# A change to a kernel

A Trainium2 kernel in Tile. Each change is traced through the code before it is run; then its result is given, and at the end why.

## The inputs

From the reference program:

~~~python
D_MODEL = 1024
BATCH = 1
SEQ = 512
DEPTH = 1
HEAD_DIM = 64
DIFF_HEADS = 4
DIFF_QK = 2 * HEAD_DIM
DIFF_V = 2 * HEAD_DIM
DIFF_WIDTH = DIFF_HEADS * DIFF_V
SWA_Q_HEADS = 8
SWA_KV_HEADS = 2
SWA_GROUP = SWA_Q_HEADS // SWA_KV_HEADS
SWA_WIDTH = SWA_Q_HEADS * HEAD_DIM
WINDOW = 128
BLOCK = 128
MIX_WIDTH = DIFF_WIDTH + SWA_WIDTH
N_ATT_HEADS = SWA_Q_HEADS + DIFF_HEADS
COL_DQ = DIFF_HEADS * DIFF_QK
COL_DK = DIFF_HEADS * DIFF_QK
COL_DV = DIFF_HEADS * DIFF_V
COL_SQ = SWA_Q_HEADS * HEAD_DIM
COL_SK = SWA_KV_HEADS * HEAD_DIM
COL_SV = SWA_KV_HEADS * HEAD_DIM
IN_WIDTH = COL_DQ + COL_DK + COL_DV + COL_SQ + COL_SK + COL_SV
SPLITS = (COL_DQ, COL_DQ + COL_DK, COL_DQ + COL_DK + COL_DV, COL_DQ + COL_DK + COL_DV + COL_SQ, COL_DQ + COL_DK + COL_DV + COL_SQ + COL_SK)
PEER_HEADS = 8
N_KEYS = 128
N_EXPERTS = N_KEYS * N_KEYS
PEER_QUERY = 256
PEER_HALF = PEER_QUERY // 2
PEER_TOPK = 16
PEER_CHUNK = 128
LN_EPS = 1e-5
DEEPNORM_ALPHA = (2 * DEPTH) ** 0.25
def setup_inputs(seed: int = 0) -> dict:
    key = jax.random.key(seed)
    ks = jax.random.split(key, 20)
    f32 = jnp.float32
    def nrm(k, shape, s):
        return jax.random.normal(k, shape, f32) * s
    col = jnp.arange(IN_WIDTH)
    is_v = ((col >= SPLITS[1]) & (col < SPLITS[2])) | (col >= SPLITS[4])
    col_scale = jnp.where(is_v, DEEPNORM_BETA, 1.0).astype(f32)
    L, D = DEPTH, D_MODEL
    return {
        "x": nrm(ks[0], (BATCH, SEQ, D), 1.0),
        "c": nrm(ks[1], (BATCH, D), 1.0),
        "w_ada": nrm(ks[2], (L, D, 6 * D), D ** -0.5),
        "b_ada": nrm(ks[3], (L, 6 * D), 0.01),
        "w_in": nrm(ks[4], (L, D, IN_WIDTH), D ** -0.5) * col_scale,
        "lambda_q1": nrm(ks[5], (L, HEAD_DIM), 0.1),
        "lambda_k1": nrm(ks[6], (L, HEAD_DIM), 0.1),
        "lambda_q2": nrm(ks[7], (L, HEAD_DIM), 0.1),
        "lambda_k2": nrm(ks[8], (L, HEAD_DIM), 0.1),
        "subln_g": 1.0 + nrm(ks[9], (L, DIFF_V), 0.02),
        "sinks": nrm(ks[10], (L, SWA_Q_HEADS), 0.5),
        "w_out": nrm(ks[11], (L, MIX_WIDTH, D), MIX_WIDTH ** -0.5 * DEEPNORM_BETA),
        "ln1_g": 1.0 + nrm(ks[12], (L, D), 0.02),
        "ln1_b": nrm(ks[13], (L, D), 0.02),
        "w_pq": nrm(ks[14], (L, D, PEER_HEADS * PEER_QUERY), D ** -0.5),
        "sub_keys": nrm(ks[15], (L, PEER_HEADS, 2, N_KEYS, PEER_HALF), PEER_HALF ** -0.5),
        "u_tab": nrm(ks[16], (L, N_EXPERTS, D), D ** -0.5 * DEEPNORM_BETA),
        "v_tab": nrm(ks[17], (L, N_EXPERTS, D), DEEPNORM_BETA),
        "ln2_g": 1.0 + nrm(ks[18], (L, D), 0.02),
        "ln2_b": nrm(ks[19], (L, D), 0.02),
    }
def setup_inputs(seed=0):
    import zlib
    import numpy as np
    out = dict(_drawn_inputs(seed))
    spreads = {}
    factors = {'b_ada': 4.283,
     'lambda_q1': 8.0,
     'lambda_k1': 3.389,
     'lambda_q2': 4.881,
     'lambda_k2': 6.329,
     'subln_g': 7.271,
     'sinks': 5.878,
     'ln2_g': 2.909,
     'ln2_b': 2.842}
    for name, (base, spread) in spreads.items():
        noise = np.random.default_rng([zlib.crc32(name.encode()), seed]).standard_normal(out[name].shape)
        drawn = base * np.exp(spread * noise) if base else spread * noise
        out[name] = __import__('jax').numpy.asarray(drawn.astype(out[name].dtype))
    for name, factor in factors.items():
        out[name] = (out[name] * factor).astype(out[name].dtype)
    return out
~~~

## The kernel

This version passes the check below. Parts that the changes do not touch are left out, as marked.

~~~python
import math
from contextlib import ExitStack
import numpy as np
import concourse.bass as bass
import concourse.tile as tile
from concourse import mybir
from concourse.masks import make_identity
from concourse._compat import with_exitstack
F32 = mybir.dt.float32
F32R = mybir.dt.float32r
BF = mybir.dt.bfloat16
I32 = mybir.dt.int32
U32 = mybir.dt.uint32
AF = mybir.ActivationFunctionType
OP = mybir.AluOpType
AX = mybir.AxisListType
P = 128
D = 1024
S = 512
NT = S // P
KB = D // P
H = 8
K16 = 16
NKEY = 128
R = 64
ROUNDS = 4
X0 = ROUNDS * R
TD = S - X0
FT = TD // P
TG = 16
NTG = TD // TG
EPS = 1e-5
ALPHA = 2.0 ** 0.25
LAM0 = 0.8 - 0.6 * math.exp(-0.0)
LOWEST = -3.0e38
NB = 24
GB = 8
NS = 32
GRATE = 1.25
LAST = 6
LAG = 2
GBUF = 6
RA = 6.0
RB = 5.4
RC = 2.6
@with_exitstack
def layer(ctx: ExitStack, tc: tile.TileContext, A, out, dbg=None):
    nc = tc.nc
    dma = nc.sync.dma_start
    dbg = dbg or {}
    const = ctx.enter_context(tc.tile_pool(name="const", bufs=1))
    stream = ctx.enter_context(tc.tile_pool(name="stream", bufs=1))
    hpool = ctx.enter_context(tc.tile_pool(name="hpool", bufs=1))
    dram = ctx.enter_context(tc.tile_pool(name="dram", bufs=1, space=bass.MemoryType.DRAM))
    ident = const.tile([P, P], F32, name="ident")
    make_identity(nc, ident)
    iota = const.tile([P, P], F32, name="iota")
    mhalf = const.tile([P, 1], F32, name="mhalf")
    nc.vector.memset(mhalf, -0.5)
    modc = const.tile([P, 48], F32, name="modc")
    bada = const.tile([P, 48], F32, name="bada")
    x1_d = [dram.tile([P, D], F32, name=f"x1_d{t}") for t in range(NT)]
    h2_d = [dram.tile([P, D], F32, name=f"h2_d{t}") for t in range(2)]
    g2_d = dram.tile([1, D], F32, name="g2_d")
    a_d = [dram.tile([P, TD], F32, name=f"a_d{e}") for e in range(NS)]
    g_d = dram.tile([NTG, P, NKEY, TG], F32, name="g_d")
    pace = [None]
    def paced(ins):
        if pace[0] is not None:
            tc.add_manual_dep(ins.ins, pace[0].ins.name,
                              mybir.DependencyInfo(mybir.DependencyClass.NoSync, mybir.DependencyReason.DATA),
                              reason="spread over the blocks")
    def split(src, shape, eng_hi=None):
        hi = stream.tile(shape, F32R, name="hi", tag="hi", bufs=3)
        lo = stream.tile(shape, F32R, name="lo", tag="lo", bufs=3)
        nc.scalar.copy(hi, src)
        split.last = nc.vector.tensor_sub(lo, src, hi.bitcast(F32))
        return hi, lo
    def load_raw(src, shape):
        raw = stream.tile(shape, F32, name="raw", tag="raw", bufs=3)
        dma(raw, src)
        return raw
    def mm3(ps, lh, ll, rh, rl, first, last):
        nc.tensor.matmul(ps, lh, rh, start=first, stop=False)
        nc.tensor.matmul(ps, lh, rl, start=False, stop=False)
        nc.tensor.matmul(ps, ll, rh, start=False, stop=last)
    def rsqrt_eps(pool, src, n, scale=1.0, m=P):
        v = pool.tile([P, n], F32, name="rs_v", tag="rs_v", bufs=4)
        nc.vector.tensor_scalar(v[:m], src, scale, EPS, op0=OP.mult, op1=OP.add)
        r = pool.tile([P, n], F32, name="rs_r", tag="rs_r", bufs=4)
        nc.gpsimd.tensor_tensor(r[:m], v[:m], mhalf[:m].to_broadcast([m, n]), op=OP.pow)
        return r[:m]
    def normalize(pool, pre, half, m=P):
        st = pool.tile([P, 2, 6], F32, name="ln_st", tag="ln_st", bufs=2)
        for i in range(2):
            half(slice(i * 512, (i + 1) * 512), i)
            nc.vector.bn_stats(st[:m, i, :], pre[:m, i * 512:(i + 1) * 512])
        mv = pool.tile([P, 2], F32, name="ln_mv", tag="ln_mv", bufs=2)
        nc.vector.bn_aggr(mv[:m], st[:m])
        r = rsqrt_eps(pool, mv[:m, 1:2], 1, m=m)
        nc.vector.tensor_scalar(pre[:m], pre[:m], mv[:m, 0:1], r, op0=OP.subtract, op1=OP.mult)
    hh = hpool.tile([P, KB, S], F32R, name="hh", tag="hh")
    hl = hpool.tile([P, KB, S], F32R, name="hl", tag="hl")
    pro = ExitStack()
    psA = pro.enter_context(tc.tile_pool(name="psA", bufs=8, space=bass.MemoryType.PSUM))
    def bank(shape=None):
        t = psA.tile([P, 512], F32, name="bank", tag="bank", bufs=8)
        return t
    def row_of(pool, cols, name):
        row = pool.tile([P, D], F32, name=name, tag=name)
        for g in range(2):
            ps = bank()
            for i in range(4):
                k = g * 4 + i
                nc.tensor.matmul(ps[:, i * P:(i + 1) * P], cols[:, k:k + 1].to_broadcast([P, P]), ident,
                                 start=True, stop=True)
            nc.scalar.copy(row[:, g * 512:(g + 1) * 512], ps)
        return row
    at_stack = ExitStack()
    mixp = at_stack.enter_context(tc.tile_pool(name="mixp", bufs=1, reuse_waits="tile"))
    mh = mixp.tile([P, KB, S], F32R, name="mh")
    ml = mixp.tile([P, KB, S], F32R, name="ml")
    gp_stack = ExitStack()
    at = gp_stack.enter_context(tc.tile_pool(name="at", bufs=1, reuse_waits="tile"))
    pg = gp_stack.enter_context(tc.tile_pool(name="pg", bufs=1, reuse_waits="tile"))
    csil = pg.tile([P, D], F32, name="csil")
# ... lines 127 to 129 left out
    scale1 = const.tile([P, KB], F32, name="scale1")
    scale2 = const.tile([P, KB], F32, name="scale2")
    def gemv(which, b):
        n = which * KB + b
        c1 = slice(n, n + 1)
        w = pg.tile([P, D], F32, name="wada", tag="wada", bufs=3)
        dma(w, A["w_adaT"][n])
        junk = pg.tile([P, D], F32, name="junk", tag="junk", bufs=1)
        paced(nc.vector.scalar_tensor_tensor(junk, w, 1.0, csil, op0=OP.mult, op1=OP.mult, accum_out=modc[:, c1]))
        if which in (1, 4):
            sc = scale1 if which == 1 else scale2
            nc.vector.tensor_scalar(sc[:, b:b + 1], modc[:, c1], bada[:, c1], 1.0, op0=OP.add, op1=OP.add)
        else:
            nc.vector.tensor_add(modc[:, c1], modc[:, c1], bada[:, c1])
    def rest_mod():
        for w in (2, 4, 3, 5):
            for b in range(KB):
                gemv(w, b)
                yield
    def cols(which):
        return modc[:, which * KB:(which + 1) * KB]
    def drain(g, n=None):
        i = 0
        while n is None or i < n:
            try:
                next(g)
            except StopIteration:
                return False
            i += 1
        return True
    rest = rest_mod()
    dvn = at.tile([P, NT, 640], F32, name="dvn")
    def proj_T(src, pool, name, tag, bufs):
        hi, lo = split(load_raw(src, [P, KB, P]), [P, KB, P])
        ps = bank()
        for k in range(KB):
            mm3(ps, hi[:, k, :], lo[:, k, :], hh[:, k, :], hl[:, k, :], k == 0, k == KB - 1)
            if k % 2:
                yield
        t = pool.tile([P, S], F32, name=name, tag=tag, bufs=bufs)
        nc.scalar.copy(t, ps)
        return t
    pe_order = ExitStack()
    pe_order.enter_context(tc.manual_schedule(engines={mybir.EngineType.PE}))
    pv = [bank() for _ in range(NT)]
    pt4 = [bank() for _ in range(4)]
    for c in range(4):
        for j in range(2):
# ... lines 178 to 180 left out
            xt = pg.tile([P, S], F32, name="xt", tag="xt", bufs=2)
            dma(xt, A["xT"][:, k, :])
            if j == 0:
                dv_hl = split(load_raw(A["w_dv"][c], [P, 2, 512]), [P, 2, 512])
                t4_hl = split(load_raw(A["w_k4"][c], [P, 2, 512]), [P, 2, 512])
            nc.vector.tensor_scalar(xt, xt, scale1[:, k:k + 1], modc[:, k:k + 1], op0=OP.mult, op1=OP.add)
            nc.scalar.copy(hh[:, k, :], xt)
            nc.vector.tensor_sub(hl[:, k, :], xt, hh[:, k, :].bitcast(F32))
            for t in range(NT):
                ts_ = slice(t * P, (t + 1) * P)
                mm3(pv[t], hh[:, k, ts_], hl[:, k, ts_], dv_hl[0][:, j, :], dv_hl[1][:, j, :], k == 0, k == KB - 1)
            for t in range(4):
                ts_ = slice(t * P, (t + 1) * P)
                mm3(pt4[t], t4_hl[0][:, j, ts_], t4_hl[1][:, j, ts_], hh[:, k, :], hl[:, k, :], k == 0, k == KB - 1)
    qk4 = []
    for t in range(4):
        q = at.tile([P, S], F32, name="qk", tag="qk", bufs=6)
        nc.scalar.copy(q, pt4[t])
        qk4.append(q)
    for t in range(NT):
        nc.scalar.copy(dvn[:, t, 0:512], pv[t])
    dma(iota, A["iota"].partition_broadcast(P))
    subg = at.tile([P, P], F32, name="subg")
    dma(subg, A["subln_g"].partition_broadcast(P))
    nc.vector.tensor_scalar_mul(subg, subg, 1.0 - LAM0)
    sink = at.tile([P, 8], F32, name="sink")
    dma(sink, A["sinks"].partition_broadcast(P))
    lv = at.tile([P, 4, 64], F32, name="lv")
    dma(lv, A["lam"].partition_broadcast(P))
    lj = at.tile([P, 64], F32, name="lj")
    ls = at.tile([P, 2], F32, name="ls")
# ... lines 212 to 215 left out
    nlam = at.tile([P, 1], F32, name="nlam")
    nc.vector.scalar_tensor_tensor(nlam, ls[:, 1:2], -LAM0, ls[:, 0:1], op0=OP.add, op1=OP.subtract)
    def to_mix_T(k, m):
        ps = bank()
        for t in range(NT):
            nc.tensor.transpose(ps[:, t * P:(t + 1) * P], m[:, t, :], ident)
        nc.scalar.copy(mh[:, k, :], ps)
        nc.vector.tensor_sub(ml[:, k, :], ps, mh[:, k, :].bitcast(F32))
    def small(name, shape):
        return at.tile(shape, F32, name=name, tag=name, bufs=3)
    def diff_a(h, dq, dk):
        bias = at.tile([P, S], F32, name="dbias", tag="dbias", bufs=2)
# ... lines 228 to 230 left out
        av = at.tile([P, 10, P], F32, name="a", tag="a", bufs=2)
        for qb in (3, 2, 1, 0):
# ... lines 233 to 235 left out
            for m in range(2):
                j = 2 * qb + m
                rows = slice(64 * m, 64 * m + 64)
                ps = bank()
                nc.tensor.matmul(ps[:, :nk], dq[rows, qb * P:nk], dk[rows, :nk], start=True, stop=True)
                s = at.tile([P, S], F32, name="s", tag="s", bufs=4)
                pace[0] = nc.vector.tensor_tensor_reduce(s[:, :nk], ps[:, :nk], bias[:, (3 - qb) * P:], op0=OP.add, op1=OP.max,
# ... lines 243 to 258 left out
    def diff_av(h, po, qb, aT):
        for kb in range(qb + 1):
            nc.tensor.matmul(po[:, qb * P:(qb + 1) * P], aT[:, kb * P:(kb + 1) * P],
                             dvn[:, kb, h * P:(h + 1) * P], start=(kb == 0), stop=(kb == qb))
    def diff_b(h, st):
# ... lines 264 to 266 left out
        o = at.tile([P, NT, P], F32, name="o", tag="o", bufs=2)
        po = bank()
        for qb in (3, 2, 1, 0):
# ... lines 270 to 272 left out
            for kb in range(qb + 1):
                nc.tensor.transpose(pt[:, kb * P:(kb + 1) * P], av[:, o0 + kb, :], ident)
            aT = at.tile([P, S], F32, name="aT", tag="aT", bufs=3)
            nc.scalar.copy(aT[:, :nk], pt[:, :nk])
            fill()
            if pend:
# ... lines 279 to 282 left out
        for qb in range(NT):
            oj = at.tile([P, P], F32, name="oj", tag="oj", bufs=1)
# ... lines 285 to 290 left out
    def swa_a(j, sq, sk):
        bias = at.tile([P, 2, 256], F32, name="wbias", tag="wbias", bufs=2)
# ... lines 293 to 296 left out
        av = at.tile([P, NT, 2, 256], F32, name="a", tag="a", bufs=2)
        for qb in range(NT):
# ... lines 299 to 302 left out
            for g in range(2):
                rows = slice(64 * g, 64 * g + 64)
                pg_ = pss[g][:, :nk]
                nc.tensor.matmul(pg_, sq[rows, qb * P:(qb + 1) * P], sk[rows, k0 * P:(qb + 1) * P],
                                 start=True, stop=True)
            for g in range(2):
# ... lines 309 to 323 left out
    def swa_av(po, qb, aT):
        k0 = max(qb - 1, 0)
        nkb = qb + 1 - k0
        for g in range(2):
            for kb in range(nkb):
                c0 = qb * P + 64 * g
                nc.tensor.matmul(po[:, c0:c0 + 64], aT[:, g, kb * P:(kb + 1) * P],
                                 dvn[:, k0 + kb, 512 + 64 * g:576 + 64 * g], start=(kb == 0), stop=(kb == nkb - 1))
    def swa_b(j, st):
        av, rz = st
        pend = None
        o = at.tile([P, NT, P], F32, name="o", tag="o", bufs=2)
        po = bank()
        for qb in range(NT):
# ... lines 338 to 341 left out
            for g in range(2):
                for kb in range(nkb):
                    nc.tensor.transpose(pt[:, g * 256 + kb * P:g * 256 + (kb + 1) * P],
                                        av[:, qb, g, kb * P:(kb + 1) * P], ident)
            aT = at.tile([P, 2, 256], F32, name="waT", tag="aT", bufs=3)
            nc.scalar.copy(aT[:, :, :nk], pt.rearrange("p (g c) -> p g c", g=2)[:, :, :nk])
            fill()
            if pend:
# ... lines 350 to 360 left out
    def out_mm(t, ks):
        ts_ = slice(t * P, (t + 1) * P)
        if t not in pw:
            pw[t] = [bank() for _ in range(2)]
        for k in ks:
            for f in range(2):
                fs = slice(f * 512, (f + 1) * 512)
                mm3(pw[t][f], mh[:, k, ts_], ml[:, k, ts_], wo[k][0][:, fs], wo[k][1][:, fs], k == 0, k == KB - 1)
            yield
    def qk(b):
        return proj_T(A["w_inT"][b], at, "qk", "qk", 6)
    def filler():
# ... lines 373 to 378 left out
        ps = bank()
        for t in range(NT):
            nc.tensor.transpose(ps[:, t * P:(t + 1) * P], svT[:, t * P:(t + 1) * P], ident)
        nc.scalar.copy(dvn[:, :, 512:640], ps.rearrange("p (t c) -> p t c", t=NT))
        for j in range(4):
            q = yield from qk(8 + j)
# ... lines 385 to 387 left out
    def fill():
        quota[0] += quota[1]
        while quota[0] >= 1.0:
            quota[0] -= 1.0
            if not drain(flow, 1):
                return
    stage_a, stage_b = {}, {}
    per = (5, 5, 7, 10, 5, 4, 4, 0, 0, 0)
    for u in range(10):
        while u < 8 and u not in proj:
            drain(flow, 1)
        quota[1] = per[u] / (4.0 if u == 0 else 8.0)
        if u < 8:
            stage_a[u] = diff_a(u, *proj.pop(u)) if u < 4 else swa_a(u - 4, *proj.pop(u))
        if 0 <= u - 1 < 8:
            v = u - 1
            stage_b[v] = diff_b(v, stage_a.pop(v)) if v < 4 else swa_b(v - 4, stage_a.pop(v))
        if 0 <= u - 2:
            to_mix_T(*stage_b.pop(u - 2))
        drain(rest, 4)
    drain(flow)
    drain(rest)
    gp_stack.close()
    lt = at_stack.enter_context(tc.tile_pool(name="lt", bufs=1, reuse_waits="tile"))
    for k in range(KB):
        raw = load_raw(A["w_out"][k], [P, D])
        hi = lt.tile([P, D], F32R, name=f"wo_h{k}")
        lo = lt.tile([P, D], F32R, name=f"wo_l{k}")
        nc.scalar.copy(hi, raw)
        nc.vector.tensor_sub(lo, raw, hi.bitcast(F32))
        wo.append((hi, lo))
    ln1g = lt.tile([P, D], F32, name="ln1g")
    dma(ln1g, A["ln1_g"].partition_broadcast(P))
    ln1b = lt.tile([P, D], F32, name="ln1b")
    dma(ln1b, A["ln1_b"].partition_broadcast(P))
    lnc = lt.tile([P, 2, KB], F32, name="lnc")
    dma(lnc, A["ln1_c"])
    hs_c = lt.tile([P, 2, KB], F32, name="hs_c")
# ... lines 426 to 429 left out
    h2h = hpool.tile([P, KB, S], F32R, name="h2h", tag="hh")
    h2l = hpool.tile([P, KB, S], F32R, name="h2l", tag="hl")
    def post_ln(t):
        pre = lt.tile([P, D], F32, name="pre", tag="pre", bufs=2)
        xt = lt.tile([P, D], F32, name="xin", tag="xin", bufs=2)
        dma(xt, A["x"][t])
        def half(s, i):
            nc.vector.tensor_mul(pre[:, s], pw[t][i], g1row[:, s])
            nc.vector.scalar_tensor_tensor(pre[:, s], xt[:, s], ALPHA, pre[:, s], op0=OP.mult, op1=OP.add)
        normalize(lt, pre, half)
        return pre, xt
    def post_T(t, pre):
        for g in range(2):
            ps = bank()
            for j in range(4):
                k = 4 * g + j
                nc.tensor.transpose(ps[:, j * P:(j + 1) * P], pre[:, k * P:(k + 1) * P], ident)
            hT = lt.tile([P, 4, P], F32, name="hT", tag="hT", bufs=2)
            for j in range(4):
# ... lines 449 to 451 left out
            d = (slice(None), slice(4 * g, 4 * g + 4), slice(t * P, (t + 1) * P))
            nc.scalar.copy(h2h[d], hT)
            nc.vector.tensor_sub(h2l[d], hT, h2h[d].bitcast(F32))
    def post_x(t, pre, x1):
        nc.vector.tensor_mul(x1, pre, ln1g)
        nc.vector.tensor_add(x1, x1, ln1b)
        dma(x1_d[t], x1)
        if "x1" in dbg:
            dma(dbg["x1"][t * P:(t + 1) * P, :], x1)
        if t < 2:
            sc2row = row_of(lt, scale2, "rowtmp")
            h2 = pre
            nc.vector.tensor_mul(h2, x1, sc2row)
            sh2row = row_of(lt, cols(3), "rowtmp")
            nc.vector.tensor_add(h2, h2, sh2row)
            dma(h2_d[t], h2)
        if t == 0:
            g2row = row_of(lt, cols(5), "rowtmp")
            dma(g2_d, g2row[0:1, :])
# ... lines 471 to 478 left out
    post_T(1, ln[1][0])
    post_x(1, *ln[1])
    ln[2] = post_ln(2)
    drain(out_mm(3, range(KB)))
    post_T(2, ln[2][0])
    ln[3] = post_ln(3)
    post_T(3, ln[3][0])
    pe_order.close()
    post_x(2, *ln[2])
    post_x(3, *ln[3])
    at_stack.close()
    sel = ctx.enter_context(tc.tile_pool(name="sel", bufs=1, reuse_waits="tile"))
    vals = sel.tile([P, NT, 16, K16], F32, name="vals")
    idxs = sel.tile([P, NT, 16, K16], U32, name="idxs")
    lev = sel.tile([P, K16, K16], BF, name="lev")
    nc.vector.tensor_copy(lev, iota[:, 0:K16, None].to_broadcast([P, K16, K16]))
    def top16(src, v, ix):
        nc.vector.max(v[:, 0:8], src)
        nc.vector.max_index(ix[:, 0:8], v[:, 0:8], src)
        nc.vector.match_replace(src, v[:, 0:8], src, LOWEST)
        nc.vector.max(v[:, 8:16], src)
        nc.vector.max_index(ix[:, 8:16], v[:, 8:16], src)
    q_stack = ExitStack()
    pq = q_stack.enter_context(tc.tile_pool(name="pq", bufs=1, reuse_waits="tile"))
    skT = pq.tile([P, 16, NKEY], F32, name="skT")
    dma(skT, A["skT"])
    def scores(b, qT):
        ps = bank()
        for t in range(NT):
            nc.tensor.matmul(ps[:, t * P:(t + 1) * P], qT[:, t * P:(t + 1) * P], skT[:, b, :], start=True, stop=True)
        so = pq.tile([P, NT, NKEY], F32, name="so", tag="so", bufs=4)
        nc.scalar.copy(so.rearrange("p t n -> p (t n)"), ps)
        for t in range(NT):
            top16(so[:, t, :], vals[:, t, b, :], idxs[:, t, b, :])
    early = {}
    def u_split(e):
        return split(load_raw(A["u_T"][e], [P, KB, P]), [P, KB, P])
    prev = None
    for b in range(16):
        raw = load_raw(A["w_pqT"][b], [P, KB, P])
        hi, lo = split(raw, [P, KB, P])
        ps = bank()
        for k in range(KB):
            mm3(ps, hi[:, k, :], lo[:, k, :], h2h[:, k, :], h2l[:, k, :], k == 0, k == KB - 1)
        qT = pq.tile([P, S], F32, name="qT", tag="qT", bufs=3)
        nc.scalar.copy(qT, ps)
        if b >= 14:
            early[b - 14] = u_split(b - 14)
        if prev:
            scores(*prev)
        prev = (b, qT)
    scores(*prev)
    q_stack.close()
    pro.close()
    psV = ctx.enter_context(tc.tile_pool(name="psV", bufs=1, space=bass.MemoryType.PSUM, reuse_waits="tile"))
    psP_stack = ExitStack()
    psP = psP_stack.enter_context(tc.tile_pool(name="psP", bufs=1, space=bass.MemoryType.PSUM, reuse_waits="tile"))
    psq = [psP, 2]
    ring_stack = ExitStack()
    ring = ring_stack.enter_context(tc.tile_pool(name="ring", bufs=1, side="right", reuse_waits="tile"))
    gath = ring_stack.enter_context(tc.tile_pool(name="gath", bufs=1, side="right", reuse_waits="tile"))
    acts = {}
    pace_next = [pace[0]]
    def accbank():
        return psP.tile([P, 512], F32, name="acc", tag="acc", bufs=5)
    def vgbank():
        return psV.tile([P, 512], F32, name="vg", tag="vg", bufs=1)
    acc = [sel.tile([P, D], F32, name=f"acc{t}") for t in range(2)]
    g_stack = ExitStack()
    gp = g_stack.enter_context(tc.tile_pool(name="gp", bufs=1, reuse_waits="tile"))
    def topk(t, pool):
        v4 = vals[:, t].rearrange("p (h two) k -> p h two k", two=2)
        ixb = pool.tile([P, H, 2, K16], BF, name="ixb", tag="ixb", bufs=1)
        nc.vector.tensor_copy(ixb, idxs[:, t].rearrange("p (h two) k -> p h two k", two=2))
        cand = pool.tile([P, H, 80], F32, name="cand", tag="cand", bufs=1)
        nc.vector.tensor_tensor(cand[:, :, 0:16], v4[:, :, 0, 0:1].to_broadcast([P, H, 16]), v4[:, :, 1, :], op=OP.add)
        nc.vector.tensor_tensor(cand[:, :, 16:72].rearrange("p h (a b) -> p h a b", b=8),
                                v4[:, :, 0, 1:8, None].to_broadcast([P, H, 7, 8]),
                                v4[:, :, 1, None, 0:8].to_broadcast([P, H, 7, 8]), op=OP.add)
        nc.vector.tensor_tensor(cand[:, :, 72:80], v4[:, :, 0, 8:16], v4[:, :, 1, 0:1].to_broadcast([P, H, 8]),
                                op=OP.add)
        yield 1.1
        tv = pool.tile([P, H, K16], F32, name="tv", tag="tv", bufs=1)
        tp = pool.tile([P, H, K16], U32, name="tp", tag="tp", bufs=1)
        for h in range(H):
            top16(cand[:, h, :], tv[:, h, :], tp[:, h, :])
            yield 0.75
        pf = pool.tile([P, H, K16], F32, name="pf", tag="pf", bufs=1)
        pu = pool.tile([P, H, K16], U32, name="pu", tag="pu", bufs=1)
        ex = pool.tile([P, H, K16], F32, name="ex", tag="ex", bufs=1)
        qf = pool.tile([P, H, K16], F32, name="qf", tag="qf", bufs=1)
        ab = pool.tile([P, 2, H, K16], BF, name="ab", tag="ab", bufs=1)
        nc.vector.tensor_copy(pf, tp)
        nc.vector.tensor_scalar(pu, pf, 8.0, 8.0, op0=OP.max, op1=OP.subtract)
        nc.vector.tensor_scalar(pu, pu, 3, None, op0=OP.logical_shift_right)
        nc.vector.tensor_copy(qf, pu)
        nc.vector.tensor_scalar(ex, pf, 72.0, 0.0, op0=OP.subtract, op1=OP.max)
        nc.vector.tensor_add(ab[:, 0], qf, ex)
        nc.vector.scalar_tensor_tensor(ex, qf, 8.0, ex, op0=OP.mult, op1=OP.add)
        nc.vector.tensor_scalar(qf, pf, 16.0, 8.0, op0=OP.is_ge, op1=OP.mult)
        nc.vector.tensor_sub(pf, pf, qf)
        nc.vector.tensor_sub(ab[:, 1], pf, ex)
        yield 1.8
        i01 = pool.tile([P, 2, H, K16], F32, name="i01", tag="i01", bufs=2)
        for s in range(2):
            ixx = pool.tile([P, H, K16, K16], BF, name="ixx", tag="go", bufs=2)
            nc.scalar.copy(ixx, ixb[:, :, s, :, None].to_broadcast([P, H, K16, K16]))
            eq = pool.tile([P, H, K16, K16], BF, name="eq", tag="go", bufs=2)
            nc.vector.tensor_tensor(eq, ab[:, s, :, None, :].to_broadcast([P, H, K16, K16]),
                                    lev[:, None].to_broadcast([P, H, K16, K16]), op=OP.is_equal)
            yield 1.1
            nc.vector.tensor_mul(eq, eq, ixx)
            yield 1.1
            for w in (8, 4, 2):
                nc.vector.tensor_add(eq[:, :, 0:w, :], eq[:, :, 0:w, :], eq[:, :, w:2 * w, :])
            nc.vector.tensor_add(i01[:, s], eq[:, :, 0, :], eq[:, :, 1, :])
            yield 1.4
        g = pool.tile([P, H, K16], F32, name="g", tag="g", bufs=2)
        nc.vector.tensor_sub(g, tv, tv[:, :, 0:1].to_broadcast([P, H, K16]))
        nc.scalar.activation(g, g, AF.Exp)
        zg = pool.tile([P, H], F32, name="zg", tag="zg", bufs=1)
        nc.vector.tensor_reduce(zg, g, axis=AX.X, op=OP.add)
        nc.vector.reciprocal(zg, zg)
        nc.vector.tensor_mul(g, g, zg[:, :, None].to_broadcast([P, H, K16]))
        yield 1.0
        return i01, g
    iota8 = gp.tile([P, P, 8], BF, name="iota8")
    nc.scalar.copy(iota8, iota[:, :, None].to_broadcast([P, P, 8]))
    def make_g(t, pool):
        i01, g = best[t]
        ps = accbank()
        nc.tensor.transpose(ps[:, 0:P], i01[:, 0].rearrange("p h k -> p (h k)"), ident)
        nc.tensor.transpose(ps[:, P:2 * P], i01[:, 1].rearrange("p h k -> p (h k)"), ident)
        nc.tensor.transpose(ps[:, 2 * P:3 * P], g.rearrange("p h k -> p (h k)"), ident)
        iT = pool.tile([P, 3, P], F32, name="iT", tag="iT", bufs=1)
        nc.scalar.copy(iT.rearrange("p a t -> p (a t)"), ps[:, :3 * P])
        iTb = pool.tile([P, P], BF, name="iTb", tag="iTb", bufs=1)
        nc.scalar.copy(iTb, ps[:, :P])
        for tg in range(P // TG):
            dst = (t * P - X0) // TG + tg
            stage = pool.tile([P, NKEY, TG], F32, name="stage", tag="stage", bufs=2)
            for q in range(TG // 8):
                t0 = tg * TG + q * 8
                oh0 = pool.tile([P, P, 8], BF, name="oh0", tag="oh0", bufs=2)
                nc.vector.tensor_tensor(oh0, iTb[:, None, t0:t0 + 8].to_broadcast([P, P, 8]), iota8, op=OP.is_equal)
                oh1 = pool.tile([P, 8, P], F32, name="oh1", tag="oh1", bufs=2)
                nc.vector.tensor_tensor(oh1, iT[:, 1, t0:t0 + 8, None].to_broadcast([P, 8, P]),
                                        iota[:, None, :].to_broadcast([P, 8, P]), op=OP.is_equal)
                go = pool.tile([P, 8, P], F32, name="go", tag="go", bufs=2)
                for i in range(8):
                    nc.scalar.activation(go[:, i, :], oh0[:, :, i], AF.Copy, scale=iT[:, 2, t0 + i:t0 + i + 1])
                for u in range(2):
                    ps = accbank()
                    for i in range(4):
                        nc.tensor.matmul(ps[:, i * P:(i + 1) * P], oh1[:, 4 * u + i, :], go[:, 4 * u + i, :],
                                         start=True, stop=True)
                    w = q * 8 + u * 4
                    (nc.scalar.copy if u == 0 else nc.vector.tensor_copy)(
                        stage[:, :, w:w + 4].rearrange("p i t -> p t i"), ps.rearrange("p (t i) -> p t i", t=4))
                if q < TG // 8 - 1:
                    yield
            dma(g_d[dst], stage)
            yield
    best = {}
    budget = [0.0]
    lists = {}
    def prep(t):
        i01, g = best[t]
        ef = gath.tile([P, P], F32, name="ef", tag="ef", bufs=1)
        nc.vector.scalar_tensor_tensor(ef, i01[:, 0].rearrange("p h k -> p (h k)"), float(NKEY),
                                       i01[:, 1].rearrange("p h k -> p (h k)"), op0=OP.mult, op1=OP.add)
        ei = gath.tile([P, P], I32, name="ei", tag="ei", bufs=1)
        nc.vector.tensor_copy(ei, ef)
        ps = accbank()
        nc.tensor.transpose(ps[:, 0:P], ef, ident)
        eT = gath.tile([P, P], I32, name=f"eT{t}")
        nc.vector.tensor_copy(eT, ps[:, 0:P])
        gv = g.rearrange("p h k -> p (h k)")
        for r in range(2 * t, min(2 * t + 2, ROUNDS)):
            rows = slice((r % 2) * R, (r % 2) * R + R)
            ei2 = gath.tile([P, R], I32, name=f"ei2_{r}")
            gw = gath.tile([P, R], F32, name=f"gw{r}")
# ... lines 661 to 665 left out
    def all_topk(pool):
        for t in range(NT):
            best[t] = yield from topk(t, pool)
            if t < 2:
                prep(t)
                yield 0.8
    def all_g(pool, tk):
        for t in range(X0 // P, NT):
            while t not in best:
                budget[0] -= next(tk, 0.0)
            yield from make_g(t, pool)
    wz = gath.tile([P, 2, 32, 32], F32, name="wz")
    nc.gpsimd.memset(wz, 0.0)
    COST = 1.5
    def fetch(tab, col):
        b = gath.tile([P, D], F32, name="gb", tag="gb", bufs=GBUF)
        nc.gpsimd.indirect_dma_start(out=b, out_offset=None, in_=A[tab],
                                     in_offset=bass.IndirectOffsetOnAxis(ap=col, axis=0))
        return b
    def gather_rounds():
        for r in range(ROUNDS):
            t, pb = r // 2, (r % 2) * R
            while r not in lists:
                yield 1e9
            ei2, gw, eT = lists[r]
            h2n = gath.tile([P, D], F32, name="h2n", tag="h2n", bufs=1)
            for kk in range(2):
                dma(h2n[kk * R:kk * R + R, :], h2_d[t][pb:pb + R, :])
            dots = gath.tile([P, R], F32, name="dots", tag="dots", bufs=1)
            for j in range(R):
                b = fetch("u_tab", ei2[:, j:j + 1])
                paced(nc.vector.scalar_tensor_tensor(b, b, 1.0, h2n, op0=OP.mult, op1=OP.mult,
                                                     accum_out=dots[:, j:j + 1]))
                yield COST
            nc.scalar.activation(dots, dots, AF.Gelu)
            w2 = gath.tile([P, R], F32, name="w2", tag="w2", bufs=1)
            nc.vector.tensor_mul(w2, gw, dots)
            wa = gath.tile([P, P], F32, name="wa", tag="wa", bufs=1)
            nc.scalar.copy(wa[0:R, 0:R], w2[0:R, :])
            dma(wa[0:R, R:2 * R], w2[R:2 * R, :])
            ps = vgbank()
            nc.tensor.transpose(ps[:, 0:R], wa[0:R, :], ident[0:R, 0:R])
            nc.scalar.copy(wz.rearrange("p g a m -> p g (a m)")[:, :, 0:1024:33],
                           ps[:, 0:R].rearrange("p (g a) -> p g a", g=2))
            vg = [None]
            pend = []
            def flush():
                if vg[0] is None:
                    vg[0] = vgbank()
                a, bs = pend.pop(0)
                for f in range(2):
                    for q in range(2):
                        c0 = 32 * (2 * f + q)
                        nc.tensor.matmul(vg[0][c0:c0 + 32, :], wz[:, q, a, :], bs[q][:, f * 512:(f + 1) * 512],
                                         start=a == 0, stop=a == 31)
            for a in range(32):
                bs = []
                for q in range(2):
                    bs.append(fetch("v_tab", eT[:, pb + 32 * q + a:pb + 32 * q + a + 1]))
                    yield COST
                pend.append((a, bs))
                if len(pend) > LAG:
                    flush()
            while pend:
                flush()
            vr = gath.tile([P, 512], F32, name="vr", tag="vr", bufs=1)
            nc.scalar.copy(vr, vg[0])
            for f in range(2):
                dma(acc[t][pb:pb + R, f * 512:(f + 1) * 512], vr[f * R:f * R + R, :])
    def pull(gen, us):
        while us > 0:
            try:
                us -= next(gen)
            except StopIteration:
                return us
        return us
    def u_block(e):
        hi, lo = early.pop(e) if e in early else u_split(e)
        ps = psq[0].tile([P, TD], F32, name="st", tag="st", bufs=psq[1])
        for k in range(KB):
            mm3(ps, hi[:, k, :], lo[:, k, :], h2h[:, k, X0:], h2l[:, k, X0:], k == 0, k == KB - 1)
        pace[0], pace_next[0] = pace_next[0], split.last
        a = ring.tile([P, TD], F32, name="a_r", tag="a_r", bufs=NB + 1)
        nc.scalar.activation(a, ps, AF.Gelu)
        acts[e] = a
    def keep(e):
        if NB <= e < NB + NS:
            dma(a_d[e - NB], acts[e])
            acts[e] = None
    tk = all_topk(gp)
    gg = all_g(gp, tk)
    gt = gather_rounds()
    c1 = c2 = 0.0
    for e in range(NB + NS):
        u_block(e)
        keep(e)
        budget[0] = pull(tk, budget[0] + (3.0 if 1 not in best else 1.8))
        if 1 in best:
            c1 += GRATE
            while c1 >= 1.0:
                c1 -= 1.0
                drain(gg, 1)
        if 0 in lists:
            c2 = pull(gt, c2 + RA)
    drain(gg)
    g_stack.close()
    psP_stack.close()
    psQ = ctx.enter_context(tc.tile_pool(name="psQ", bufs=1, space=bass.MemoryType.PSUM, reuse_waits="tile"))
    psq[:] = [psQ, 2]
    v_stack = ExitStack()
    vp = v_stack.enter_context(tc.tile_pool(name="vp", bufs=1, reuse_waits="tile"))
    pacc = [[psQ.tile([P, 512], F32, name=f"pacc{t}{f}") for f in range(2)] for t in range(FT)]
    order = list(range(NB)) + list(range(NB + NS, NKEY)) + list(range(NB, NB + NS))
    def g_load(e):
        gl = vp.tile([P, NTG, GB * TG], F32, name="gl", tag="gl", bufs=2)
        dma(gl, g_d.rearrange("g p i t -> p g (i t)")[:, :, e * TG:(e + GB) * TG])
        return gl
    def v_block(n):
        e = order[n]
        raw = vp.tile([P, D], F32, name="vraw", tag="vraw", bufs=3)
        dma(raw, A["v_blk"][e])
        if n < NKEY - 4:
            hi, lo = split(raw, [P, D])
        else:
            hi, lo = (b[:, n - NKEY + 4, :] for b in tail[1:])
            nc.scalar.copy(hi, raw)
            nc.vector.tensor_sub(lo, raw, hi.bitcast(F32))
        a = acts.pop(e)
        if a is None:
            a = vp.tile([P, TD], F32, name="a_b", tag="a_b", bufs=2)
            dma(a, a_d[e - NB])
        w = vp.tile([P, TD], F32, name="w", tag="w", bufs=2)
        i = e % GB
        nc.vector.tensor_mul(w.rearrange("p (g t) -> p g t", t=TG), a.rearrange("p (g t) -> p g t", t=TG),
                             gl[:, :, i * TG:(i + 1) * TG])
        wp, nb = (vp, 4) if n < NKEY - 3 else (tail[0], 3)
        wh = wp.tile([P, FT * P], F32R, name="wh", tag="wh", bufs=nb)
        wl = wp.tile([P, FT * P], F32R, name="wl", tag="wl", bufs=nb)
        nc.scalar.copy(wh, w[:, 0:FT * P])
        pace[0], pace_next[0] = pace_next[0], nc.vector.tensor_sub(wl, w[:, 0:FT * P], wh.bitcast(F32))
        return n, hi, lo, wh, wl
    def v_mm(t, blk, halves=(0, 1)):
        n, hi, lo, wh, wl = blk
        ts_ = slice(t * P, (t + 1) * P)
        for f in halves:
            fs = slice(f * 512, (f + 1) * 512)
            mm3(pacc[t][f], wh[:, ts_], wl[:, ts_], hi[:, fs], lo[:, fs], n == 0, n == NKEY - 1)
    c2 = 0.0
    tail = [None]
    last = []
    out_r = out.rearrange("t p d -> (t p) d")
    for n in range(NKEY):
        if order[n] % GB == 0:
            gl = g_load(order[n])
        if n + NB + NS < NKEY:
            u_block(n + NB + NS)
            c2 = pull(gt, c2 + RB)
        else:
            c2 = pull(gt, c2 + RC)
        if n == NKEY - 16:
            pull(gt, 1e9)
            ring_stack.close()
            fin = ctx.enter_context(tc.tile_pool(name="fin", bufs=1, side="right", reuse_waits="tile"))
            tail[0] = fin
            g2r, ln2g, ln2b = (fin.tile([P, D], F32, name=nm) for nm in ("g2r", "ln2g", "ln2b"))
            dma(g2r, g2_d[0].partition_broadcast(P))
            dma(ln2g, A["ln2_g"].partition_broadcast(P))
            dma(ln2b, A["ln2_b"].partition_broadcast(P))
            hi4 = hpool.tile([P, 4, D], F32R, name="hi4", tag="hh")
            lo4 = hpool.tile([P, 4, D], F32R, name="lo4", tag="hl")
            tail += [hi4, lo4]
            def residual(r0, m):
                xr = fin.tile([P, D], F32, name=f"xr{r0}")
                i = 0
                while i < m:
                    t, p0 = divmod(r0 + i, P)
                    k = min(m - i, P - p0)
                    dma(xr[i:i + k, :], x1_d[t][p0:p0 + k, :])
                    i += k
                return xr
            parts = ((0, P), (P, P), (X0, P), (X0 + P, P))
            xrs = {r0: residual(r0, m) for r0, m in parts}
            def finish(r0, m, src):
                pre = fin.tile([P, D], F32, name=f"pre{r0}")
                xr = xrs[r0]
                def half(s, f):
                    nc.vector.tensor_mul(pre[:m, s], src[f], g2r[:m, s])
                    nc.vector.scalar_tensor_tensor(pre[:m, s], xr[:m, s], ALPHA, pre[:m, s],
                                                   op0=OP.mult, op1=OP.add)
                normalize(vp, pre, half, m)
                for f in range(2):
                    fs = slice(f * 512, (f + 1) * 512)
                    nc.vector.tensor_mul(pre[:m, fs], pre[:m, fs], ln2g[:m, fs])
                    nc.vector.tensor_add(pre[:m, fs], pre[:m, fs], ln2b[:m, fs])
                    dma(out_r[r0:r0 + m, fs], pre[:m, fs])
        if n == NKEY - 12:
            finish(0, P, (acc[0][:, 0:512], acc[0][:, 512:1024]))
            finish(P, P, (acc[1][:, 0:512], acc[1][:, 512:1024]))
        blk = v_block(n)
        if n < NKEY - LAST:
            for t in range(FT):
                v_mm(t, blk)
        else:
            last.append(blk)
    for t in range(FT):
        for f in range(2):
            for blk in last:
                v_mm(t, blk, halves=(f,))
        finish(X0 + t * P, P, pacc[t])
    v_stack.close()
def layout(inp):
    c = np.ascontiguousarray
# ... lines 878 to 885 left out
    def kblk(w):
        n = w.shape[1] // P
        return c(w.reshape(KB, P, n, P).transpose(2, 1, 0, 3))
    qk = [w_in[:, 0:1024]]
# ... lines 890 to 905 left out
    arr["w_pqT"] = kblk(np.asarray(inp["w_pq"])[0])
    arr["skT"] = c(np.asarray(inp["sub_keys"])[0].reshape(16, NKEY, P).transpose(2, 0, 1))
    u = np.asarray(inp["u_tab"])[0]
    v = np.asarray(inp["v_tab"])[0]
    arr["u_tab"] = c(u)
    arr["v_tab"] = c(v)
    arr["u_T"] = c(u.reshape(NKEY, P, KB, P).transpose(0, 3, 2, 1))
    arr["v_blk"] = c(v.reshape(NKEY, P, D))
    arr["iota"] = np.arange(P, dtype=np.float32)
    slopes = np.exp2((-8.0 * np.arange(1, 13) / 12).astype(np.float32)).astype(np.float32)
# ... lines 916 to 922 left out
def build(arrays, dbg_shapes=None):
    import concourse.bacc as _bacc
    nc = _bacc.Bacc("TRN2", target_bir_lowering=False, num_devices=1)
    A = {n: nc.dram_tensor(n, a.shape, mybir.dt.from_np(a.dtype), kind="ExternalInput").ap()
         for n, a in arrays.items()}
    out = nc.dram_tensor("out", (NT, P, D), F32, kind="ExternalOutput").ap()
    dbg = {n: nc.dram_tensor(n, s, F32, kind="ExternalOutput").ap() for n, s in (dbg_shapes or {}).items()}
    with tile.TileContext(nc) as tc:
        layer(tc, A, out, dbg)
    return nc
def kernel(**inputs):
    from concourse.bass_utils import run_bass_kernel_spmd as _run
    arrays = layout(inputs)
    nc = build(arrays)
    r = _run(nc, [arrays], core_ids=[0])
    return r.results[0]["out"].reshape(1, S, D)
~~~

## The check

Each version is built for the chip and then run in the instruction-level simulator with its race detector on. The run must end, and the outputs must be finite and agree with the reference within bounds. A version can fail by a data race, a semaphore race, a deadlock, NaN or inf, wrong values, a read of memory that it has not written, or a refusal by the build. The simulator fills memory that was never written with NaN and refuses most reads of bytes that still belong to an earlier tile. Tile gives a tile its slot at its first write; tiles of one tag take their slots in the order in which the code first writes them, while other ready work may be reordered; a deadlock over slots is found when the kernel is built.

## Change 1, to the kernel above

~~~diff
--- before.py
+++ after.py
@@ -33,16 +33,16 @@
 ALPHA = 2.0 ** 0.25
 LAM0 = 0.8 - 0.6 * math.exp(-0.0)
 LOWEST = -3.0e38
-NB = 24
+NB = 16
 GB = 8
-NS = 32
-GRATE = 1.25
+NS = 56
+GRATE = 0.6
 LAST = 6
 LAG = 2
-GBUF = 6
-RA = 6.0
-RB = 5.4
-RC = 2.6
+GBUF = 8
+RA = 4.2
+RB = 4.5
+RC = 4.5
 @with_exitstack
 def layer(ctx: ExitStack, tc: tile.TileContext, A, out, dbg=None):
     nc = tc.nc
@@ -77,13 +77,13 @@
         split.last = nc.vector.tensor_sub(lo, src, hi.bitcast(F32))
         return hi, lo
     def load_raw(src, shape):
-        raw = stream.tile(shape, F32, name="raw", tag="raw", bufs=3)
+        raw = stream.tile(shape, F32, name="raw", tag="raw", bufs=4)
         dma(raw, src)
         return raw
     def mm3(ps, lh, ll, rh, rl, first, last):
         nc.tensor.matmul(ps, lh, rh, start=first, stop=False)
         nc.tensor.matmul(ps, lh, rl, start=False, stop=False)
-        nc.tensor.matmul(ps, ll, rh, start=False, stop=last)
+        return nc.tensor.matmul(ps, ll, rh, start=False, stop=last)
     def rsqrt_eps(pool, src, n, scale=1.0, m=P):
         v = pool.tile([P, n], F32, name="rs_v", tag="rs_v", bufs=4)
         nc.vector.tensor_scalar(v[:m], src, scale, EPS, op0=OP.mult, op1=OP.add)
@@ -487,7 +487,11 @@
     post_x(2, *ln[2])
     post_x(3, *ln[3])
     at_stack.close()
-    sel = ctx.enter_context(tc.tile_pool(name="sel", bufs=1, reuse_waits="tile"))
+    gath_stack = ExitStack()
+    gath = gath_stack.enter_context(tc.tile_pool(name="gath", bufs=1, side="right", reuse_waits="tile"))
+    acc = [gath.tile([P, D], F32, name=f"acc{t}") for t in range(2)]
+    sel_stack = ExitStack()
+    sel = sel_stack.enter_context(tc.tile_pool(name="sel", bufs=1, reuse_waits="tile"))
     vals = sel.tile([P, NT, 16, K16], F32, name="vals")
     idxs = sel.tile([P, NT, 16, K16], U32, name="idxs")
     lev = sel.tile([P, K16, K16], BF, name="lev")
@@ -534,16 +538,14 @@
     psP_stack = ExitStack()
     psP = psP_stack.enter_context(tc.tile_pool(name="psP", bufs=1, space=bass.MemoryType.PSUM, reuse_waits="tile"))
     psq = [psP, 2]
-    ring_stack = ExitStack()
+    ring_stack = gath_stack
     ring = ring_stack.enter_context(tc.tile_pool(name="ring", bufs=1, side="right", reuse_waits="tile"))
-    gath = ring_stack.enter_context(tc.tile_pool(name="gath", bufs=1, side="right", reuse_waits="tile"))
     acts = {}
     pace_next = [pace[0]]
     def accbank():
         return psP.tile([P, 512], F32, name="acc", tag="acc", bufs=5)
     def vgbank():
         return psV.tile([P, 512], F32, name="vg", tag="vg", bufs=1)
-    acc = [sel.tile([P, D], F32, name=f"acc{t}") for t in range(2)]
     g_stack = ExitStack()
     gp = g_stack.enter_context(tc.tile_pool(name="gp", bufs=1, reuse_waits="tile"))
     def topk(t, pool):
@@ -633,7 +635,7 @@
                         nc.tensor.matmul(ps[:, i * P:(i + 1) * P], oh1[:, 4 * u + i, :], go[:, 4 * u + i, :],
                                          start=True, stop=True)
                     w = q * 8 + u * 4
-                    (nc.scalar.copy if u == 0 else nc.vector.tensor_copy)(
+                    nc.scalar.copy(
                         stage[:, :, w:w + 4].rearrange("p i t -> p t i"), ps.rearrange("p (t i) -> p t i", t=4))
                 if q < TG // 8 - 1:
                     yield
@@ -682,6 +684,12 @@
         nc.gpsimd.indirect_dma_start(out=b, out_offset=None, in_=A[tab],
                                      in_offset=bass.IndirectOffsetOnAxis(ap=col, axis=0))
         return b
+    mark = [None]
+    def behind(ins):
+        if mark[0] is not None:
+            tc.add_manual_dep(ins.ins, mark[0].ins.name,
+                              mybir.DependencyInfo(mybir.DependencyClass.NoSync, mybir.DependencyReason.DATA),
+                              reason="after the block's products")
     def gather_rounds():
         for r in range(ROUNDS):
             t, pb = r // 2, (r % 2) * R
@@ -716,8 +724,8 @@
                 for f in range(2):
                     for q in range(2):
                         c0 = 32 * (2 * f + q)
-                        nc.tensor.matmul(vg[0][c0:c0 + 32, :], wz[:, q, a, :], bs[q][:, f * 512:(f + 1) * 512],
-                                         start=a == 0, stop=a == 31)
+                        behind(nc.tensor.matmul(vg[0][c0:c0 + 32, :], wz[:, q, a, :], bs[q][:, f * 512:(f + 1) * 512],
+                                                start=a == 0, stop=a == 31))
             for a in range(32):
                 bs = []
                 for q in range(2):
@@ -725,6 +733,7 @@
                     yield COST
                 pend.append((a, bs))
                 if len(pend) > LAG:
+                    flush()
                     flush()
             while pend:
                 flush()
@@ -743,8 +752,9 @@
         hi, lo = early.pop(e) if e in early else u_split(e)
         ps = psq[0].tile([P, TD], F32, name="st", tag="st", bufs=psq[1])
         for k in range(KB):
-            mm3(ps, hi[:, k, :], lo[:, k, :], h2h[:, k, X0:], h2l[:, k, X0:], k == 0, k == KB - 1)
+            m = mm3(ps, hi[:, k, :], lo[:, k, :], h2h[:, k, X0:], h2l[:, k, X0:], k == 0, k == KB - 1)
         pace[0], pace_next[0] = pace_next[0], split.last
+        mark[0] = m
         a = ring.tile([P, TD], F32, name="a_r", tag="a_r", bufs=NB + 1)
         nc.scalar.activation(a, ps, AF.Gelu)
         acts[e] = a
@@ -769,6 +779,7 @@
             c2 = pull(gt, c2 + RA)
     drain(gg)
     g_stack.close()
+    sel_stack.close()
     psP_stack.close()
     psQ = ctx.enter_context(tc.tile_pool(name="psQ", bufs=1, space=bass.MemoryType.PSUM, reuse_waits="tile"))
     psq[:] = [psQ, 2]
@@ -782,8 +793,7 @@
         return gl
     def v_block(n):
         e = order[n]
-        raw = vp.tile([P, D], F32, name="vraw", tag="vraw", bufs=3)
-        dma(raw, A["v_blk"][e])
+        raw = load_raw(A["v_blk"][e], [P, D])
         if n < NKEY - 4:
             hi, lo = split(raw, [P, D])
         else:
@@ -809,7 +819,7 @@
         ts_ = slice(t * P, (t + 1) * P)
         for f in halves:
             fs = slice(f * 512, (f + 1) * 512)
-            mm3(pacc[t][f], wh[:, ts_], wl[:, ts_], hi[:, fs], lo[:, fs], n == 0, n == NKEY - 1)
+            mark[0] = mm3(pacc[t][f], wh[:, ts_], wl[:, ts_], hi[:, fs], lo[:, fs], n == 0, n == NKEY - 1)
     c2 = 0.0
     tail = [None]
     last = []
@@ -822,7 +832,7 @@
             c2 = pull(gt, c2 + RB)
         else:
             c2 = pull(gt, c2 + RC)
-        if n == NKEY - 16:
+        if n == NKEY - 14:
             pull(gt, 1e9)
             ring_stack.close()
             fin = ctx.enter_context(tc.tile_pool(name="fin", bufs=1, side="right", reuse_waits="tile"))
@@ -858,7 +868,7 @@
                     nc.vector.tensor_mul(pre[:m, fs], pre[:m, fs], ln2g[:m, fs])
                     nc.vector.tensor_add(pre[:m, fs], pre[:m, fs], ln2b[:m, fs])
                     dma(out_r[r0:r0 + m, fs], pre[:m, fs])
-        if n == NKEY - 12:
+        if n == NKEY - 11:
             finish(0, P, (acc[0][:, 0:512], acc[0][:, 512:1024]))
             finish(P, P, (acc[1][:, 0:512], acc[1][:, 512:1024]))
         blk = v_block(n)
~~~

### Trace

1. The diff, in order.
- Constants: `NB` 24 to 16, `NS` 32 to 56, `GRATE` 0.6, `GBUF` 6 to 8, and `RA`, `RB`, `RC`. They set the depth of `a_r`, the number of `a_d` tiles, the depth of `gb` and the pacing.
- `load_raw`: tag `raw` goes to 4 slots. `mm3` returns its last matmul.
- `gath` opens earlier, on the right, under `gath_stack`. `acc` moves from `sel` to `gath`. `sel` gets its own `sel_stack`.
- `ring_stack = gath_stack`; the old `gath` and `acc` lines go.
- `make_g`: both evacuations run on ScalarE.
- `mark`/`behind`: a NoSync edge from the last block matmul to each `vg` matmul. One more `flush()`.
- `u_block` and `v_mm` set `mark`. `sel_stack.close()` is added.
- `v_block` loads through `load_raw`. The `fin` setup moves to trip 114, the first `finish` calls to trip 117.

2. Do the indices still agree with `NB` and `NS`? The first loop runs e = 0..71, and `keep` spills 16..71 into `a_d[0..55]`, which has 56 tiles. `order` is 0..15, then 72..127, then 16..71. Trip 0 makes block 72 and uses 0; trip 16 makes 88 and uses 72; trip 55 makes 127 and uses 111. The ring holds at most 17 live tiles, matching `NB + 1`. Trips 72..127 take `None` and load `a_d[e - NB]`. The run starts 0, 72 and 16 are multiples of 8, so `gl` is renewed at the right blocks.

3. Does the doubled `flush()` empty an empty list or starve `gb`? After a = 2, `pend` holds 3 pairs, six of the 8 `gb` slots; two flushes leave one pair. At a = 4 it holds 3 again and falls to 1. At a = 30 it falls to 1 and a = 31 makes 2, which `while pend: flush()` takes. Pops stay in order, so `start=a == 0` comes first and `stop=a == 31` last, once per quadrant.

4. Can the `behind` edges close a cycle? `mark[0]` always names a PE matmul written earlier in the code, in `u_block` or `v_mm`. That matmul needs earlier loads, splits and PSUM slots, none of which needs the later `vg` matmul. The edges point backwards only. The data waits on the `gb` tiles remain those Tile generates.

5. Is the all-ScalarE evacuation legal? The Trainium skill's PSUM page lets ScalarE read PSUM. The destination is the SBUF tile `stage` in fp32, and both column ranges `w:w + 4` are still written for u = 0 and 1, so the bytes covered are the same.

6. Does the shared `raw` tag fit `v_block`? `[P, KB, P]` and `[P, D]` are both 4096 bytes per partition. The DMA writes each tile before `split` or the tail copy reads it, in code order `u_block` then `v_block`.

7. Space while `gp` is open, bytes per partition, from the printed tiles: `const` 1504; `stream` 4 + 3 + 3 slots of 4096 = 40960; `hpool` 32768; `sel` 8704; `gp` 50464; `ring` 17 × 1024 = 17408. `gath`: `acc` 8192, `ef` and `ei` 1024, `eT` 1024, `ei2` and `gw` 2048, `wz` 8192, `gb` 32768, `h2n` 4096, `dots`, `w2` and `wa` 1024, `vr` 2048, sum 60416. The total is 212224 against about 212,800. It fits by about 600 bytes. Part of `prep` is left out; nothing is assumed of it.

8. Space with `lt`: `const` 1504, `stream` 40960, `hpool` 32768, `mixp` 32768, and `lt` about 102400 (`wo` 65536, two gains 8192, `pre` and `xin` 16384, `hT` 4096, `rowtmp` and the `g1row` tile 8192) plus several hundred bytes of small tiles. That is near 211000, under the limit by the printed tiles.

9. Does `sel_stack.close()` cut off a reader? `vals`, `idxs` and `lev` are read in `topk`. `drain(gg)` pulls `tk` until `best[3]` exists, so every `topk` is traced before the close. The gather lists lie in `gath`. `g_stack` closes first, so the nesting is right.

10. Who still needs `gath` when it closes? At trip 114 `pull(gt, 1e9)` ends the gather rounds, so the four rounds' `dma(acc[t][pb:pb + R, ...], vr[...])` writes are traced. Next comes `ring_stack.close()`. That name is now `gath_stack`, so the close ends `ring` and then `gath`, and `gath` contains `acc`. Before the change `acc` was in `sel`, held by `ctx`, and outlived this close.

11. Is `acc` read after that? At trip 117: `finish(0, P, (acc[0][:, 0:512], acc[0][:, 512:1024]))`, and again with `acc[1]`. `half` reads `src[f]` together with `g2r`: `nc.vector.tensor_mul(pre[:m, s], src[f], g2r[:m, s])`. The close comes at 114 and the reads at 117. No line copies `acc` elsewhere in between.

12. What takes the freed bytes? `fin` opens on `side="right"` just after the close, with `g2r`, `ln2g` and `ln2b` (12288 bytes), four `xr` (16384), four `pre` (16384) and the tail `wh`/`wl` (6144): 51200 bytes in the region `gath` left. `acc` was the first allocation in `gath`, and `g2r` is the first in `fin`. If the first tile of each pool sits at the right edge, `g2r` and `ln2g` take the bytes of `acc[0]` and `acc[1]`. With the opposite order inside a pool, `acc` could lie in the 9216 bytes that `fin` does not reach. The printed lines do not fix that order.

13. What follows on an overlap? A tile's release depends on all its accessors, and the trip-117 multiply is an accessor of `acc[0]`. The DMA into `g2r` needs those bytes, so it waits for the release of `acc[0]`. The multiply reads `g2r`, so it waits for that DMA. Release waits for multiply, multiply for `g2r`, `g2r` for release: a cycle over slots. If the release instead counted only accessors before the close, the multiply would read bytes now owned by a `fin` tile. In the second case `acc` has no owner that protects it.

14. Other tail places: `hi4` and `lo4` reuse tags `hh` and `hl`, whose last reader is `u_block(127)` at trip 55, before trip 114. `pacc`, `st` and `vg` use 4 + 2 + 1 banks.

15. Weighing. Steps 2 to 9 and 14 close. The fault is the lifetime of `acc`: its pool ends at trip 114 and `finish` reads it at 117 beside tiles placed in the freed region. The likeliest first sign is the slot cycle, found at build; next is a refused read of another tile's bytes. A pass would need `fin` to miss `acc` by placement, or to put over it only tiles that the multiplies do not need. The forecast is a deadlock.

Verdict before the run: it deadlocks (chance of passing: 13 in 100).

### Result

The version deadlocked.

~~~text
DeadlockException: Deadlock detected!
Tile w_15114 (needed by I-15115, InstTensorTensor from kernel.py::809) is waiting for a slot of tag 'w' (without tag= or offset=, a tile's tag is its name) of pool 'vp' (bufs=2); all of that tag's slots are held by w_15090, w_15102.
If the tiles on a line above must be live at the same time, raise bufs= for their tag or give some of them another tag.
  line 946, in kernel: nc = build(arrays)
  line 940, in build: with tile.TileContext(nc) as tc:
~~~

## Trying a fix

Steps 10 to 13 found it. By the spacing of the tile numbers, `w_15090`, `w_15102` and `w_15114` are likely trips 125 to 127. The first two stay held because their `wh`/`wl` lie in `fin`, stuck behind `acc`. `acc` needs a pool that outlives `gath`.

~~~diff
--- before.py
+++ after.py
@@ -488,7 +488,8 @@
     post_x(3, *ln[3])
     at_stack.close()
+    accp = ctx.enter_context(tc.tile_pool(name="accp", bufs=1, side="right", reuse_waits="tile"))
+    acc = [accp.tile([P, D], F32, name=f"acc{t}") for t in range(2)]
     gath_stack = ExitStack()
     gath = gath_stack.enter_context(tc.tile_pool(name="gath", bufs=1, side="right", reuse_waits="tile"))
-    acc = [gath.tile([P, D], F32, name=f"acc{t}") for t in range(2)]
     sel_stack = ExitStack()
     sel = sel_stack.enter_context(tc.tile_pool(name="sel", bufs=1, reuse_waits="tile"))
~~~

`accp` stays open past both `finish` calls at trip 117, so no `fin` tile can take the bytes of `acc`, and the `wh` of trips 125 to 127 need not wait for it. It opens on the right before `gath`, so the pools still nest. The 8192 bytes only change pools: the 212224 total of step 7 stands, and the tail has room. The risks are that thin margin and a fault hidden behind this one. Chance of passing: 87 in 100.

The patched version passed the check.

The run confirms that `acc` in its own longer-lived pool ends the deadlock; it does not show which `fin` tile lay over `acc`, and the patched version was not run on a chip. The patch cures the fault for the check. It gives up only the placing of `acc` inside `gath`, so its 8192 bytes are no longer free for `fin`. The cause states as fact that `wh` and `wl` were "stuck behind `acc`"; that is inferred, not printed.

## Why change 1 failed

The rule comes from the code and Tile's slot rules: a tile placed on an earlier tile's bytes waits for that tile's release, and the release depends on every access, also one traced after the pool's close. Before the change `acc` lay in `sel`, which `ctx` held open to the end, so `fin` could not be placed over it.

On a chip. The build stops while the instructions are being ordered, so no program exists and nothing reaches a chip.

The trace in hindsight. Steps 10 to 13 decided it and hold: the pool of `acc`, the close, the later reads and the release cycle.

Steps 12 and 13 rested on an unprinted placement, as step 12 says. The runs bear out a cycle through the pool of `acc`, but not that `g2r` is the overlapping tile. The trace did not foresee that the report would appear at tag `w`. The patched version keeps the `gath_stack` merge, so the early close did harm only through `acc`.

To carry over. When a change moves a tile to another pool or merges two pool stacks, find the close of that pool and every access of the tile traced after it. Such an access is safe in itself, since the release waits for it. It deadlocks when the access, or work it waits for, needs a tile placed on the freed bytes, so look at what a new pool on the same side puts there. A deadlock message may name a tag downstream of the tile that lost its lifetime.
